# A change to a kernel

A Trainium2 kernel in raw Bass. Each change is traced through the code before it is run; then its result is given, and at the end why.

## The inputs

From the reference program:

~~~python
D_MODEL = 1024
BATCH = 1
SEQ = 256
DEPTH = 2
N_MIXERS = 2
N_A = (DEPTH + 1) // 2
N_B = DEPTH // 2
LRU_WIDTH = D_MODEL
N_LRU_BLOCKS = 4
LRU_BLOCK = LRU_WIDTH // N_LRU_BLOCKS
CONV_WIDTH = 4
LRU_C = 8.0
A_MIN = 0.9
A_MAX = 0.999
HEAD_DIM = 64
N_HEADS = D_MODEL // HEAD_DIM
Q_BLOCK = 128
D_FF = int(math.ceil(8 * D_MODEL / 3 / 256)) * 256
RMS_EPS = 1e-6
DEPTH_2 = 1
MOBA_HEADS = 8
MOBA_HEAD_DIM = 64
MOBA_BLOCK = 256
MOBA_TOPK = 3
MOBA_Q_CHUNK = 64
DIFF_HEADS = 4
DIFF_HEAD_DIM = 64
ATTN_Q_BLOCK = 128
ROPE_THETA = 10000.0
N_GROUPS = 4
EXPERTS_PER_GROUP = 8
N_EXPERTS = N_GROUPS * EXPERTS_PER_GROUP
EXPERT_TOPK = 2
D_EXPERT = 512
NORM_EPS = 1e-6
NEG_INF = -1e30
MOBA_WIDTH = MOBA_HEADS * MOBA_HEAD_DIM
DIFF_QK_WIDTH = DIFF_HEADS * 2 * DIFF_HEAD_DIM
DIFF_V_WIDTH = DIFF_HEADS * 2 * DIFF_HEAD_DIM
_SEGMENTS = (MOBA_WIDTH, MOBA_WIDTH, MOBA_WIDTH, DIFF_QK_WIDTH, DIFF_QK_WIDTH, DIFF_V_WIDTH, D_MODEL, D_MODEL)
IN_WIDTH = sum(_SEGMENTS)
def setup_inputs(seed=0):
    out = dict(first_inputs(seed))
    for name, value in second_inputs(seed + 1).items():
        if name != "x":
            out[name + "_2"] = value
    return out
def setup_inputs(seed=0):
    import zlib
    import numpy as np
    out = dict(_drawn_inputs(seed))
    spreads = {}
    factors = {'lru_gate_b': 8.0,
     'b_ada_2': 3.224,
     'norm1_g_2': 8.0,
     'lambda_q1_2': 8.0,
     'lambda_k1_2': 8.0,
     'lambda_k2_2': 8.0,
     'diff_subln_g_2': 8.0,
     'norm2_g_2': 5.242,
     'b_group_2': 7.684,
     'b_expert_2': 8.0,
     'final_g_2': 2.949}
    for name, (base, spread) in spreads.items():
        noise = np.random.default_rng([zlib.crc32(name.encode()), seed]).standard_normal(out[name].shape)
        drawn = base * np.exp(spread * noise) if base else spread * noise
        out[name] = jnp.asarray(drawn.astype(out[name].dtype))
    for name, factor in factors.items():
        out[name] = (out[name] * factor).astype(out[name].dtype)
    return out
~~~

## The kernel

This version passes the check below. Parts that the changes do not touch are left out, as marked.

~~~python
from contextlib import ExitStack
import numpy as np
import concourse.bass as bass
from concourse import mybir
F32 = mybir.dt.float32
F32R = mybir.dt.float32r
BF16 = mybir.dt.bfloat16
I32 = mybir.dt.int32
ALU = mybir.AluOpType
ACT = mybir.ActivationFunctionType
AX_X = mybir.AxisListType.X
P = 128
SEQ = 256
D = 1024
KC = D // P
TC = SEQ // P
# ... lines 17 to 20 left out
HD = 64
N_EXP, N_GRP, GRP = 32, 4, 8
D_EXP = 512
EC = D_EXP // P
SLOTS = 2 * SEQ
# ... lines 26 to 31 stand in the diff
LAM_INIT = 0.2
HALF = KC // 2
C_ID, C_AFTER, C_BEFORE, C_ONES, C_ROT, C_STICK, C_NEG = 0, 128, 256, 384, 512, 640, 1024
C_IOTA = 1408
C_ROW = C_IOTA + GRP
N_CONST = C_ROW + 1
# ... lines 38 to 43 left out
RING = [n for n in UNITS if not n.startswith("ffn")]
PLACES = 3
UNIT = 4096
FFN_UNIT = 6144
MATRIX = 4096
EXPERT = 3 * MATRIX
EXPERT_SLOTS = 3
# ... lines 51 to 68 left out
SPLIT = ["km", "vm", "qd", "kd", "vd", "gm0", "gm1", "gd0", "gd1", "pm", "pd", "out0", "out1"]
# ... lines 70 to 74 left out
ADA_GROUP = 4
ADA_EARLY = 10
def program(nc, a, mod_dram, out):
    with ExitStack() as ctx:
        def sb(name, shape, dt=F32):
            return ctx.enter_context(nc.sbuf_tensor(name, shape, dt))
        def sem(name):
            return ctx.enter_context(nc.semaphore(name))
        with (nc.sbuf_tensor("parts", [P, EXPERT], F32R) as parts, nc.sbuf_tensor("parts_f", [P, EXPERT], F32R) as parts_f,
              nc.sbuf_tensor("parts_0", [P, UNIT], F32R) as parts_0, nc.sbuf_tensor("parts_1", [P, UNIT], F32R) as parts_1,
              nc.sbuf_tensor("parts_2", [P, UNIT], F32R) as parts_2):
            pass
        wbuf = sb("wbuf", [P, EXPERT_SLOTS * EXPERT])
        ring_f = wbuf[:, 3 * MATRIX:6 * MATRIX]
        ring_a = wbuf[:, 6 * MATRIX:9 * MATRIX]
        xT = sb("xT", [P, KC, SEQ])
        with nc.sbuf_tensor("big_parts", [P, 2048 + 9728], F32R) as big_parts:
            pass
# ... lines 93 to 98 stand in the diff
            pass
        rstd = sb("rstd", [P, SEQ])
        ada = sb("ada", [P, 48])
        gain = sb("gain", [P, 2, KC])
        small = sb("small", [P, 400])
        bias36 = sb("bias36", [P, N_GRP + N_EXP])
        info = sb("info", [1, 3 * N_EXP], I32)
        turned_mod = cols[:, R_CW:R_CW + 2 * KC]
        both_parts = small[:, 324:324 + N_ROUTE]
        before_half, ones_half, mask_half = count_half[:, 0:P], count_half[:, P:2 * P], count_half[:, 2 * P:2 * P + 2 * N_EXP]
        ps = ctx.enter_context(nc.psum_tensor("ps", [P, 8, 512], F32))
        ident = cst[:, C_ID:C_ID + P]
        after = cst[:, C_AFTER:C_AFTER + P]
        before = cst[:, C_BEFORE:C_BEFORE + P]
        ones = cst[:, C_ONES:C_ONES + P]
# ... lines 114 to 119 left out
        def flat(lo, n):
            return big[:, lo:lo + n]
        def fm(lo, k=KC):
# ... lines 123 to 149 left out
        rope = flat(TMP, 512)
        rope_t = flat(TMP + 512, 512)
        rope_u = flat(TMP + 1024, 512)
        ada_place = [wbuf[:, at:at + UNIT].rearrange("p (j f) -> p j f", j=ADA_GROUP) for at in (2 * MATRIX, 3 * MATRIX + FFN_UNIT)]
        c_row = wbuf[:, 6 * MATRIX - D:6 * MATRIX]
# ... lines 155 to 182 stand in the diff
        HI_AT = (FFN_UNIT, 0)
        X_AT = (MATRIX, FFN_UNIT + MATRIX)
        x_part = [parts_f[:, at:at + KC * SEQ].rearrange("p (k t) -> p k t", k=KC) for at in X_AT]
        merged_part = x_part
        qm_part = [region.rearrange("p (k t) -> p k t", k=4) for region in (big_parts[:, WORK:WORK + 1024], parts[:, 2 * MATRIX:2 * MATRIX + 1024])]
        qd_part = [parts[:, at:at + 1024].rearrange("p (k t) -> p k t", k=4) for at in (2 * MATRIX + 1024, 2 * MATRIX + 2048)]
# ... lines 189 to 208 left out
        dve_ch, act_ch = sem("dve_ch"), sem("act_ch")
# ... lines 210 to 224 left out
            sem(n) for n in ("osq_done", "osum_done", "oroot_done", "on_ready"))
        gate_done, gate_ev = sem("gate_done"), sem("gate_ev")
        merged_ready = sem("merged_ready")
        mod_stored, mod_turned, route_sum, route_shift = (sem(n) for n in ("mod_stored", "mod_turned", "route_sum", "route_shift"))
        part_done, part_ev, row_sq, half_ms, row_rstd, logit_read, zero_ready, h2_hi, h2_lo = (
# ... lines 230 to 237 stand in the diff
        def steps(name):
            return [sem(f"{name}_first"), sem(f"{name}_more")]
        xw_ready, gu_done, silu_done, hid_done, hidT_pe, hidT_ev, down_done, y_ev, comb_ready = (
            steps(n) for n in ("xw_ready", "gu_done", "silu_done", "hid_done", "hidT_pe", "hidT_ev", "down_done", "y_ev", "comb_ready"))
        more_done = sem("more_done")
        w_hi, w_lo, in_hi, in_lo = (sem(n) for n in ("w_hi", "w_lo", "in_hi", "in_lo"))
        rows_end, rows_kept, gate_in, final_in = (sem(n) for n in ("rows_end", "rows_kept", "gate_in", "final_in"))
# ... lines 245 to 247 left out
        def unit_view(name):
            at = RING.index(name) % PLACES * UNIT
# ... lines 250 to 255 left out
        def unit_parts(name):
            k = 4 if name[0] in "po" else KC
            hi, lo = HI_AT[SPLIT.index(name) % 2], (parts_0, parts_1, parts_2)[RING.index(name) % PLACES]
# ... lines 259 to 319 left out
        gu_place = [wbuf[:, s * EXPERT:s * EXPERT + 2 * MATRIX].rearrange("p (m k f) -> p m k f", m=2, k=KC) for s in range(EXPERT_SLOTS)]
        d_place = [kf(wbuf[:, s * EXPERT + 2 * MATRIX:(s + 1) * EXPERT], EC) for s in range(EXPERT_SLOTS)]
        def window(start, w):
            at = nc.s_assert_within(start + w * WIN, 0, SLOTS, skip_runtime_bounds_check_because="w * WIN is less than the expert's slots, which end by SLOTS, or w is 0")
            return bass.ds(at, WIN)
# ... lines 325 to 329 left out
        def load_gate_up(eng, s, e):
            for m, w in enumerate(("w_gate_2", "w_up_2")):
                eng.dma_start(gu_place[s][:, m], a[w][0, bass.ds(e, 1)].rearrange("e (p k) f -> p (e k) f", k=KC)).then_inc(gu_loaded[s], 16)
        def load_down(eng, s, e):
            eng.dma_start(d_place[s], a["w_down_2"][0, bass.ds(e, 1)].rearrange("e p k f -> p (e k) f")).then_inc(d_loaded[s], 16)
        block = ctx.enter_context(nc.Block())
        @block.sync
        def _(sp):
# ... lines 338 to 373 left out
            sp.dma_start(cst[:, 0:C_ONES], a["constants"][:, 0:C_ONES]).then_inc(const_in, 16)
            sp.dma_start(cst[:, C_ROT:], a["constants"][:, C_ROT:]).then_inc(const_in, 16)
            sp.dma_start(bias36[:], a["rows"][:, 0:N_GRP + N_EXP].to_broadcast([P, N_GRP + N_EXP])).then_inc(lam_in, 16)
            sp.dma_start(small[:, 0:4 * HD], a["rows"][:, N_GRP + N_EXP:].to_broadcast([P, 4 * HD])).then_inc(lam_in, 16)
# ... lines 378 to 390 left out
            load_gate_up(sp, 0, 0)
            sp.wait_ge(h_ready, 4 * KC)
            sp.dma_start(rope, a["rope"]).then_inc(rope_in, 16)
            for name in RING[RING.index("qd"):]:
# ... lines 395 to 404 stand in the diff
                sp.wait_ge(down_done[0], e + 1)
                load_down(sp, s, e + EXPERT_SLOTS)
            sp.wait_ge(mod_stored, 48)
            sp.wait_ge(spread_pe, 2)
            for h in range(2):
                sp.dma_start(gate_tile[h * WIN:(h + 1) * WIN], mod_dram[2:3, h * 512:(h + 1) * 512].to_broadcast([WIN, 512])).then_inc(gate_in, 16)
            sp.wait_ge(info_ready, 1)
# ... lines 412 to 416 left out
            sp.wait_ge(gu_done[0], e + 1)
            for j in range(LAST_PARTS):
                ks = slice(j * KC // LAST_PARTS, (j + 1) * KC // LAST_PARTS)
                for m, w in enumerate(("w_gate_2", "w_up_2")):
                    sp.dma_start(gu_place[s][:, m, ks], a[w][0, e].rearrange("(p k) f -> p k f", k=KC)[:, ks]).then_inc(last_loaded[j], 16)
            sp.wait_ge(down_done[0], e + 1 - EXPERT_SLOTS)
            load_down(sp, s, e)
            sp.wait_ge(gu_done[0], N_EXP + 1)
            sp.dma_start(final_row.rearrange("p h f -> p (h f)"), a["final_row"].to_broadcast([P, D])).then_inc(final_in, 16)
# ... lines 426 to 429 left out
            sp.wait_ge(stored, 16 * 2 * TC)
        @block.gpsimd
        def _(pool):
            wait_used(pool, f"ffn0_{FFN_STEPS - 1}")
            pool.dma_start(c_row, a["c_2"].to_broadcast([P, D])).then_inc(c_in, 16)
# ... lines 435 to 439 left out
            for v, at in enumerate((gain[:, 1], ada[:, 24:32], ada[:, 40:48])):
                pool.dma_start(mod_dram[v].rearrange("(k p) -> p k", p=P), at, allow_slow_non_contiguous=True).then_inc(mod_stored, 16)
            pool.wait_ge(mod_stored, 48)
            pool.dma_start(turned_mod.rearrange("p (v k) -> p v k", v=2), mod_dram[0:2].rearrange("v (p k) -> p v k", k=KC)).then_inc(mod_turned, 16)
            pool.wait_ge(av_done, PAIRS)
# ... lines 445 to 471 stand in the diff
            def link(ins):
                n_chain[0] += 1
                ins.then_inc(act_ch, 1)
                act.wait_ge(act_ch, n_chain[0])
# ... lines 476 to 482 left out
            def norm_root(n):
                act.wait_ge(sum_done, n + 1)
                link(nc.scalar.activation(rstd[:], ps[:, SUM_BANK[n], 0:SEQ], ACT.Ln, scale=1.0 / D, bias=eps_col))
                nc.scalar.activation(rstd[:], rstd[:], ACT.Exp, scale=-0.5).then_inc(root_done, 1)
            def norm_shift(n, shift):
                for k in range(KC):
                    act.wait_ge(h_part, KC * (n - 3) + k + 1)
                    nc.scalar.activation(hT[:, k], hT[:, k], ACT.Identity, bias=ada[:, shift + k:shift + k + 1]).then_inc(h_ready, 1)
            def copy_pair(name, dst, func=ACT.Copy, scale=1.0):
                wait_tile(act, name)
                nc.scalar.activation(dst, bank(name), func, scale=scale).then_inc(evac_sem(name), 1)
# ... lines 494 to 502 left out
            nc.scalar.activation(small[:, 272:280], small[:, 272:280], ACT.Ln, bias=1.0).then_inc(sp8_ready, 1)
            def split_g(slot, loads):
                act.wait_ge(fi_loaded[slot], 32 * loads)
                nc.scalar.activation(fg_part[0], ffn_views(slot)[0], ACT.Copy).then_inc(fg_hi, 1)
            def split_u(slot):
                nc.scalar.activation(fu_part[0], ffn_views(slot)[1], ACT.Copy).then_inc(fu_hi, 1)
# ... lines 509 to 543 left out
            for hf in range(2):
                act.wait_ge(tanh_kept, hf + 1)
                half = tb[:, HALF * hf:HALF * hf + HALF]
                nc.scalar.activation(half, half, ACT.Sqrt).then_inc(mult_done, 1)
            def ffn_norm(n, layer):
                norm_square(n)
                norm_root(n)
                for k in range(KC):
                    act.wait_ge(h_part, KC * layer + k + 1)
                    nc.scalar.activation(h_part_of[0][:, k], hT[:, k], ACT.Copy).then_inc(fh_hi, 1)
# ... lines 554 to 639 left out
            for b in range(4):
                nc.scalar.activation(x_part[0][:, 2 * b:2 * b + 2], hT[:, 2 * b:2 * b + 2], ACT.Copy).then_inc(fh_hi, 1)
# ... lines 642 to 665 left out
            def pt_copy(u):
# ... lines 667 to 669 left out
                nc.scalar.activation(ptb[u % 2], ps[:, 2 + u % 2, 0:384], ACT.Copy).then_inc(pt_evac, 1)
            def av_copy(c):
                act.wait_ge(av_done, c + 1)
                nc.scalar.activation((qm_part[0] if c < 4 else qd)[:, c % 4], ps[:, 6 + c % 2, 0:256], ACT.Copy).then_inc(av_evac, 1)
            def gate(c):
                act.wait_ge(gate_done, c + 1)
                nc.scalar.activation((gm if c < 4 else gd)[:, 2 * (c % 4):2 * (c % 4) + 2], ps[:, c % 2, :], ACT.Tanh, scale=0.5).then_inc(gate_ev, 1)
# ... lines 677 to 698 left out
            nc.scalar.activation(sums, sums, ACT.Exp, scale=-0.5).then_inc(oroot_done, 1)
            for i in range(2):
                act.wait_ge(on_ready, i + 1)
                nc.scalar.activation(qd_part[0][:, 2 * i:2 * i + 2], qd[:, 2 * i:2 * i + 2], ACT.Copy).then_inc(in_hi, 1)
            hi_unit("out0")
            for i in range(4):
                act.wait_ge(merged_ready, i + 1)
                nc.scalar.activation(merged_part[0][:, 2 * i:2 * i + 2], gm[:, 2 * i:2 * i + 2], ACT.Copy).then_inc(in_hi, 1)
            hi_unit("out1")
            order = (0, 2, 1, 3)
            for i, q in enumerate(order):
                act.wait_ge(htok_pe, i + 1)
# ... lines 711 to 714 left out
            act.wait_ge(row_sq, 4)
            for c in range(TC):
                ins = nc.scalar.activation(small[:, 294 + c:295 + c], small[:, 289 + 2 * c:290 + 2 * c], ACT.Ln, scale=1.0 / D, bias=small[:, 292 + c:293 + c])
            link(ins)
            nc.scalar.activation(small[:, 294:296], small[:, 294:296], ACT.Exp, scale=-0.5).then_inc(row_rstd, 1)
# ... lines 720 to 727 stand in the diff
                                           bias=small[:, 96 + c:97 + c], accum_out=small[:, 110 + c:111 + c])
            ins.then_inc(gexp_done, 1)
            for q in range(4):
# ... lines 731 to 751 stand in the diff
                    act.wait_ge(more_done, before_more + w + 1)
                act_window(0, e)
            act.add_instruction(mybir.InstLoadActFuncSet(name=nc.get_next_instruction_name(), act_func_set_id=EXP_LN_TABLE, ins=[], outs=[]))
            for c in range(TC):
# ... lines 756 to 762 left out
                nc.scalar.activation(small[:, 294 + c:295 + c], small[:, 294 + c:295 + c], ACT.Exp, scale=-0.5).then_inc(fin_rstd, 1)
        @block.vector
        def _(dve):
            n_chain = [0]
            def link(ins):
                n_chain[0] += 1
                ins.then_inc(dve_ch, 1)
                dve.wait_ge(dve_ch, n_chain[0])
# ... lines 771 to 779 left out
            nc.vector.memset(ones, 1.0).then_inc(ones_ready, 1)
# ... lines 781 to 798 left out
            def subtract(lo, whole, hi, hi_sem, count, done):
                dve.wait_ge(hi_sem, count)
                nc.vector.tensor_tensor(lo, whole, hi.bitcast(F32), ALU.subtract).then_inc(done, 1)
# ... lines 802 to 888 left out
            def lo_half(name, i):
                hi, lo = (halves(v)[i] for v in unit_parts(name))
# ... lines 891 to 923 left out
            def ada_product(u, j):
                w, at = ada_place[u % 2][:, j], ADA_GROUP * u + j
# ... lines 926 to 1055 left out
            for i in range(4):
# ... lines 1057 to 1059 left out
                nc.vector.scalar_tensor_tensor(out=g2, in0=g2, scalar=1.0, in1=bank(f"ym{i}").rearrange("p (k t) -> p k t", k=2), op0=ALU.add, op1=ALU.mult).then_inc(evac_sem(f"ym{i}"), 1)
# ... lines 1061 to 1066 left out
            for i in range(4):
# ... lines 1068 to 1071 left out
                nc.vector.scalar_tensor_tensor(out=g2, in0=g2, scalar=1.0, in1=bank(f"yd{i}").rearrange("p (k t) -> p k t", k=2), op0=ALU.add, op1=ALU.mult).then_inc(evac_sem(f"yd{i}"), 1)
                wait_evac(dve, f"yd{i}")
                nc.vector.tensor_tensor(gm[:, 2 * i:2 * i + 2], gm[:, 2 * i:2 * i + 2], g2, ALU.add).then_inc(merged_ready, 1)
# ... lines 1075 to 1087 left out
            def sm(lo, n=1):
                return small[:, lo:lo + n]
# ... lines 1090 to 1095 left out
            for h in range(2):
                rows = slice(h * WIN, (h + 1) * WIN)
# ... lines 1098 to 1100 left out
            V.memset(zero_half, 0.0).then_inc(zero_ready, 1)
            dve.wait_ge(row_sq, 2)
            V.tensor_scalar(sm(292, 2), sm(288, 4).rearrange("p (c h) -> p h c", c=TC)[:, 0], 1.0 / D, EPS, ALU.mult, ALU.add).then_inc(half_ms, 1)
            dve.wait_ge(part_done, 1)
            V.tensor_copy(part_logits, ps[:, 4, 0:SEQ]).then_inc(part_ev, 1)
# ... lines 1106 to 1114 left out
            V.tensor_scalar(sm(96, 2), sm(GMAX, 2), -1.0, None, ALU.mult).then_inc(gmax_done, 1)
# ... lines 1116 to 1133 left out
            V.tensor_tensor(sm(112, 2), sm(T2, 2), sm(118, 2), ALU.subtract).then_inc(m2_ready, 1)
            first_max(own, GRP, T2, own, 116)
            for lo, chosen in ((O1, first), (O2, own)):
                ins = V.tensor_tensor(spread_out(lo), chosen.unsqueeze(2).to_broadcast([P, TC, N_GRP, GRP]), group_of, ALU.mult)
            link(ins)
            V.tensor_tensor(mask_half, sm(O1, 64), sm(O2, 64), ALU.add).then_inc(mask_ready, 1)
# ... lines 1140 to 1157 stand in the diff
            link(V.reciprocal(sm(154, 2), sm(154, 2)))
            link(V.tensor_tensor(sm(156, 2), sm(154, 2), sm(114, 2), ALU.mult))
            for i, lo in enumerate((384, 386, 154, 156)):
                for c in range(TC):
                    ins = V.tensor_scalar(spread[:, i // 2, (i % 2) * SEQ + c * P:(i % 2) * SEQ + (c + 1) * P], ident, sm(lo + c), None, ALU.mult)
            ins.then_inc(spread_ready, 1)
            link(V.tensor_tensor(sm(32, 32), sm(32, 32), sm(START, 32), ALU.subtract))
# ... lines 1165 to 1177 stand in the diff
            link(ins)
# ... lines 1179 to 1190 stand in the diff
                    ins = V.scalar_tensor_tensor(out=(comb, comb_t)[i][q], in0=slot_bc[:, i * SEQ:(i + 1) * SEQ], scalar=row_slot[:, bass.ds(at, 1)],
                                                 in1=weight_bc[:, i * SEQ:(i + 1) * SEQ], op0=ALU.is_equal, op1=ALU.mult)
                ins.then_inc(comb_ready[q], 1)
                dve.wait_ge(comb_ready[q], 2 * count + (1 if q else 2))
# ... lines 1195 to 1201 stand in the diff
                    dve.wait_ge(more_done, before_more + w + 1)
                dve_window(0, e, e)
            def add_rows(c, hf):
                at = x_tok[:, c, hf * 512:(hf + 1) * 512]
                V.tensor_tensor(at, ps[:, 4 + 2 * c + hf, :], at, ALU.add).then_inc(fin_add, 1)
            def half_mean(c):
                dve.wait_ge(fin_sq, 2 * c + 1)
                V.tensor_scalar(small[:, 292 + c:293 + c], small[:, 288 + 2 * c:289 + 2 * c], 1.0 / D, EPS, ALU.mult, ALU.add).then_inc(fin_half, 1)
# ... lines 1210 to 1218 left out
            for c in range(TC):
                dve.wait_ge(fin_rstd, c + 1)
                dve.wait_ge(fin_add, 2 * TC)
                for hf in range(2):
                    at = (slice(None), c, slice(hf * 512, (hf + 1) * 512))
                    V.scalar_tensor_tensor(out=otok[at], in0=x_tok[at], scalar=small[:, 294 + c:295 + c], in1=final_row[:, hf], op0=ALU.mult, op1=ALU.mult).then_inc(fin_ev, 1)
        @block.tensor
        def _(pe):
            mm = nc.tensor.matmul
# ... lines 1228 to 1307 left out
            def ffn(layer):
                base = layer * FFN_STEPS
                def half(w, b, wait_rows):
# ... lines 1311 to 1355 left out
            def scores(c):
# ... lines 1357 to 1362 left out
                for lo, hi, ks, q0 in ((0, 256, 0, 0), (256, 384, P, P)):
                    for h in range(2):
                        rows = slice(h * HD, (h + 1) * HD)
# ... lines 1366 to 1441 left out
            def pair_scores(c):
# ... lines 1443 to 1445 left out
                for h in range(2):
                    rows = slice(h * HD, (h + 1) * HD)
                    mm(ps[:, 4 + h, 0:128], q[rows, c4, 0:P], k[rows, c4, 0:P], start=True, stop=True)
                for h in range(2):
                    rows = slice(h * HD, (h + 1) * HD)
# ... lines 1451 to 1519 left out
            for i in range(4):
                if i == 2:
                    pe.wait_ge(route_sum, 1)
                    mm(ps[:, 7, 0:N_ROUTE], ones, small[:, 160:160 + N_ROUTE], start=True, stop=True).then_inc(route_shift, 1)
# ... lines 1524 to 1530 left out
            for b in range(4):
# ... lines 1532 to 1536 left out
                for c in range(TC):
                    for k in range(2 * b, 2 * b + 2):
                        ins = nc.tensor.transpose(ps[:, 2 * c + k // 4, (k % 4) * P:(k % 4 + 1) * P], xT[:, k, c * P:(c + 1) * P], ident)
                    if b % 2 == 1:
                        ins.then_inc(htok_pe, 1)
            pe.wait_ge(part_ev, 1)
            for c in range(TC):
# ... lines 1544 to 1581 stand in the diff
                        rows = slice(h * WIN, (h + 1) * WIN)
                        ins = mm(ps[:, 4 + 2 * c + h, :], comb[q][rows, c * P:(c + 1) * P], yE[q][rows, :], start=False, stop=stop, skip_group_check=True)
                    if stop:
                        ins.then_inc(y2_done, 1)
# ... lines 1586 to 1605 stand in the diff
                for i, j in enumerate((0, 1, 0, 1)):
                    for h in range(2):
                        ins = mm(ps[h * WIN:(h + 1) * WIN, 2, :], hidT[:, j, (i // 2) * WIN:(i // 2 + 1) * WIN], d_place[s][:, i, h * 512:(h + 1) * 512],
                                 start=(i == 0), stop=(i == EC - 1))
                ins.then_inc(down_done[q], 1)
            def expert(e, s, loads):
                def combine_previous():
                    pe.wait_ge(y_ev[0], e + 1)
                    pe.wait_ge(comb_ready[0], 2 * e + 1)
                    combine(0)
                n_more, before_more = more_windows(pe, e)
                with pe.If(n_more > 0), pe.Fori(0, n_more) as w:
                    pe.wait_ge(y_ev[0], e + 1)
                    pe_window(1, before_more + w, s, loads, lambda: None)
                    pe.wait_ge(y_ev[1], before_more + w + 1)
                    pe.wait_ge(comb_ready[1], 2 * (before_more + w) + 2)
# ... lines 1622 to 1632 stand in the diff
def constant_arrays():
    i = np.arange(P)
    table = np.zeros((P, N_CONST), np.float32)
    table[:, C_ID:C_ID + P] = np.eye(P)
    table[:, C_AFTER:C_AFTER + P] = np.where(i[:, None] >= i[None, :], -1.0, 0.0)
    table[:, C_BEFORE:C_BEFORE + P] = i[:, None] < i[None, :]
    table[:, C_ONES:C_ONES + P] = 1.0
    half = HD // 2
# ... lines 1641 to 1655 left out
    slots = np.broadcast_to(np.arange(SLOTS, dtype=np.float32), (P, SLOTS)).copy()
# ... lines 1657 to 1690 left out
~~~

## The check

Each version is built for the chip and then run in the instruction-level simulator with its race detector on. The run must end, and the outputs must be finite and agree with the reference within bounds. A version can fail by a data race, a semaphore race, a deadlock, NaN or inf, wrong values, a read of memory that it has not written, or a refusal by the build. The simulator fills memory that was never written with NaN and refuses most reads of bytes that still belong to an earlier tile.

## Change 1, to the kernel above

~~~diff
--- before.py
+++ after.py
@@ -26,6 +26,7 @@
 SC = SLOTS // P
 WIN = 64
 SLOT_PAD = SLOTS + WIN
+FIRST = 256
 EPS = 1e-6
 SCALE = HD ** -0.5
 NEG = -1e30
@@ -93,6 +94,8 @@
         with nc.sbuf_tensor("big_half", [P, 2 * (2048 + 9728)], BF16) as big_half:
             pass
         big = sb("big", [P, 2048 + 9728])
+        with nc.sbuf_tensor("cst_parts", [P, N_CONST], F32R) as cst_parts:
+            pass
         cst = sb("cst", [P, N_CONST])
         cols = sb("cols", [P, N_ROWS_A + N_ROWS_B])
         with nc.sbuf_tensor("rstd_half", [P, 2 * SEQ], BF16) as count_half:
@@ -155,28 +158,32 @@
         pbuf = [flat(TMP + 384 * i, 384) for i in range(2)]
         ptb = [flat(TMP + 768 + 384 * i, 384) for i in range(2)]
         h2tok = flat(2048, 2048).rearrange("p (c f) -> p c f", c=TC)
-        h2_part = [big_parts[:, lo:lo + 2048].rearrange("p (c f) -> p c f", c=TC) for lo in (0, 2048)]
-        pick = big_parts[:, 4096:5120].rearrange("p (c s) -> p c s", c=TC)
+        h2_low = big_parts[:, 2048:4096].rearrange("p (c f) -> p c f", c=TC)
+        h2_high = big_parts[:, 5120:5120 + KC * SLOT_PAD].rearrange("p (k s) -> p k s", k=KC)[:, :, FIRST:FIRST + TC * P]
+        pick = [region.rearrange("p (c s) -> p c s", c=TC) for region in (big_parts[:, 4096:4608], cst_parts[:, C_STICK:C_STICK + 512])]
         x_tok = xT.rearrange("p k t -> p (k t)").rearrange("p (c f) -> p c f", c=TC)
         def turned_at(rows, q):
             return rows[:, q // 2].rearrange("t (k p) -> t p k", k=KC)[:, (q % 2) * (P // 2):(q % 2 + 1) * (P // 2)]
+        def high_at(q):
+            return h2_high[:, :, q // 2 * P:(q // 2 + 1) * P].rearrange("t k p -> t p k")[:, (q % 2) * (P // 2):(q % 2 + 1) * (P // 2)]
         gate_tile = flat(10752, 512)
         final_row = wbuf[:, 2 * EXPERT:2 * EXPERT + D].rearrange("p (h f) -> p h f", h=2)
-        part_logits = flat(9728, SEQ)
-        zero_half = big_half[:, 2 * 10752:2 * 10752 + 512]
-        slot_no = flat(5120, SLOTS)
-        pick_t = flat(5632, SLOTS)
+        part_logits = flat(5120, SEQ)
+        zero_half = big_half[:, 2 * 512:2 * 512 + 512]
+        slot_no = flat(9728, SLOTS)
+        pick_t = flat(10240, FIRST)
         xs = flat(5120, KC * SLOT_PAD).rearrange("p (k s) -> p k s", k=KC)
         spread = flat(10752, 1024).rearrange("p (j t) -> p j t", j=2)
         slot_bc, weight_bc = flat(9728, 512), flat(10240, 512)
         xw = [flat(2048 + i * KC * WIN, KC * WIN).rearrange("p (k s) -> p k s", k=KC) for i in range(EXPERT_SLOTS)]
-        xw_more = flat(3584, KC * WIN).rearrange("p (k s) -> p k s", k=KC)
+        xw_more = flat(11264, KC * WIN).rearrange("p (k s) -> p k s", k=KC)
         silE, hidE = flat(4096, 256), flat(4352, 256)
+        first_silE, first_hidE = rstd[:], cst[:, C_STICK + 512:C_STICK + 768]
         hidT = flat(4608, 2 * P).rearrange("p (j s) -> p j s", j=2)
         yE = [flat(512 * q, 512) for q in range(2)]
         comb = [flat(1024 + 256 * q, SEQ) for q in range(2)]
         comb_t = [flat(1536 + 256 * q, SEQ) for q in range(2)]
-        row_slot, row_slot_t = flat(4864, SEQ // WIN * N_EXP), flat(1536, SEQ // WIN * N_EXP)
+        row_slot, row_slot_t = flat(4864, SEQ // WIN * N_EXP), flat(4608, SEQ // WIN * N_EXP)
         otok = flat(2048, 2048).rearrange("p (c f) -> p c f", c=TC)
         h2tok_square = flat(5120, 2048).rearrange("p (i f) -> p i f", i=4)
         w_route, route_t = (flat(TMP + 512 * i, KC * WIN).rearrange("p (k n) -> p k n", k=KC) for i in range(2))
@@ -230,8 +237,8 @@
             sem(n) for n in ("part_done", "part_ev", "row_sq", "half_ms", "row_rstd", "logit_read", "zero_ready", "h2_hi", "h2_lo"))
         logit_done, gexp_done, gmax_done, e2_done, m2_ready, mask_ready, pos_done = (
             sem(n) for n in ("logit_done", "gexp_done", "gmax_done", "e2_done", "m2_ready", "mask_ready", "pos_done"))
-        htok_pe, htok_ev, pick_ready, spread_ready, gather_pe, gather_ev, spread_pe, spread_ev = (
-            sem(n) for n in ("htok_pe", "htok_ev", "pick_ready", "spread_ready", "gather_pe", "gather_ev", "spread_pe", "spread_ev"))
+        htok_pe, first_gu, pick_ready, spread_ready, gather_pe, gather_ev, spread_pe, spread_ev = (
+            sem(n) for n in ("htok_pe", "first_gu", "pick_ready", "spread_ready", "gather_pe", "gather_ev", "spread_pe", "spread_ev"))
         info_ready = sem("info_ready")
         gu_loaded = [sem(f"gu_loaded{i}") for i in range(EXPERT_SLOTS)]
         d_loaded = [sem(f"d_loaded{i}") for i in range(EXPERT_SLOTS)]
@@ -395,10 +402,11 @@
                 load_unit(name)
             wait_used(sp, "pd")
             load_down(sp, 0, 0)
+            load_down(sp, 2, 2)
             wait_used(sp, "out1")
-            for e in range(1, EXPERT_SLOTS):
-                load_gate_up(sp, e, e)
-                load_down(sp, e, e)
+            load_gate_up(sp, 1, 1)
+            load_down(sp, 1, 1)
+            load_gate_up(sp, 2, 2)
             def load_next(e, s):
                 sp.wait_ge(gu_done[0], e + 1 + EXPERT_SLOTS)
                 load_gate_up(sp, s, e + EXPERT_SLOTS)
@@ -445,27 +453,30 @@
             pool.dma_start(w_route, a["w_route"].rearrange("p (k n) -> p k n", k=KC)).then_inc(route_in, 16)
             pool.wait_ge(x_ready, 4 * 6)
             pool.dma_start(slot_no, a["slot_numbers"]).then_inc(slotno_in, 16)
-            for i, q in enumerate((0, 2, 1, 3)):
-                pool.wait_ge(h2_hi, i + 1)
-                nc.gpsimd.tensor_tensor(turned_at(h2_part[1], q), turned_at(h2tok, q), turned_at(h2_part[0], q).bitcast(F32), ALU.subtract).then_inc(h2_lo, 1)
             pool.wait_ge(info_ready, 1)
+            n_more = pool.value_load(info[0:1, N_EXP:N_EXP + 1], min_val=0, max_val=SEQ // WIN - 1)
+            with pool.If(n_more > 0), pool.Fori(0, n_more) as w:
+                pool.wait_ge(gather_ev, KC)
+                pool.wait_ge(spread_pe, 2)
+                nc.gpsimd.tensor_copy(xw_more, xs[:, :, window(0, w + 1)]).then_inc(xw_ready[1], 1)
+                pool.wait_ge(more_done, w + 1)
+            pool.wait_ge(info_ready, 2)
             def expert(e, s):
                 start = start_of(pool, e)
                 n_more, before_more = more_windows(pool, e)
                 with pool.If(n_more > 0), pool.Fori(0, n_more) as w:
-                    pool.wait_ge(gather_ev, KC)
+                    pool.wait_ge(gather_ev, 2 * KC)
                     pool.wait_ge(rows_end, 1)
                     nc.gpsimd.tensor_copy(xw_more, xs[:, :, window(start, w + 1)]).then_inc(xw_ready[1], 1)
                     pool.wait_ge(more_done, before_more + w + 1)
-                pool.wait_ge(gather_ev, KC)
+                pool.wait_ge(gather_ev, 2 * KC)
                 pool.wait_ge(rows_end, 1)
                 pool.wait_ge(gu_done[0], e + 1)
                 nc.gpsimd.tensor_copy(xw[s], xs[:, :, window(start, 0)]).then_inc(xw_ready[0], 1)
-            with pool.Fori(0, N_EXP // EXPERT_SLOTS) as j:
-                for s in range(EXPERT_SLOTS):
-                    expert(EXPERT_SLOTS * j + s, s)
-            for e in range(N_EXP - N_EXP % EXPERT_SLOTS, N_EXP):
-                expert(e, e % EXPERT_SLOTS)
+            with pool.Fori(0, (N_EXP - 2) // EXPERT_SLOTS) as j:
+                for i in range(1, EXPERT_SLOTS + 1):
+                    expert(EXPERT_SLOTS * j + i, i % EXPERT_SLOTS)
+            expert(N_EXP - 1, (N_EXP - 1) % EXPERT_SLOTS)
         @block.scalar
         def _(act):
             n_chain = [0]
@@ -720,8 +731,7 @@
             act.wait_ge(row_rstd, 1)
             for i, q in enumerate(order):
                 rows, scale = ps[:, q, :].rearrange("t (p k) -> t p k", k=KC), small[:, 294 + q // 2:295 + q // 2]
-                nc.scalar.activation(turned_at(h2tok, q), rows, ACT.Identity, scale=scale)
-                nc.scalar.activation(turned_at(h2_part[0], q), rows, ACT.Identity, scale=scale).then_inc(h2_hi, 1)
+                nc.scalar.activation(high_at(q), rows, ACT.Identity, scale=scale).then_inc(h2_hi, 1)
             for c in range(TC):
                 act.wait_ge(gmax_done, 1)
                 ins = nc.scalar.activation(small[:, 100 + 4 * c:104 + 4 * c], small[:, 36 * c:36 * c + 4], ACT.Exp,
@@ -731,21 +741,32 @@
                 nc.scalar.activation(x_tok[:, q // 2, (q % 2) * 512:(q % 2 + 1) * 512], ps[:, q, :], ACT.Copy).then_inc(rows_kept, 1)
             act.wait_ge(m2_ready, 1)
             nc.scalar.activation(small[:, 114:116], small[:, 112:114], ACT.Exp).then_inc(e2_done, 1)
+            nc.scalar.activation(small[:, 388:389], ones[:, 0:1], ACT.Silu)
             act.wait_ge(mod_turned, 16)
-            for k in range(KC):
-                act.wait_ge(gather_pe, k + 1)
-                nc.scalar.activation(xs[:, k, 0:SLOTS], ps[:, k % 4, :], ACT.Identity, scale=turned_mod[:, k:k + 1],
-                                     bias=turned_mod[:, KC + k:KC + k + 1]).then_inc(gather_ev, 1)
+            def gathered(half):
+                for k in range(KC):
+                    b = (4 + k // 2, (3, 1, 2, 0)[k // 2])[half]
+                    act.wait_ge(gather_pe, KC * half + k // 2 * 2 + 2)
+                    nc.scalar.activation(xs[:, k, half * FIRST:(half + 1) * FIRST], ps[:, b, k % 2 * 256:(k % 2 + 1) * 256], ACT.Identity,
+                                         scale=turned_mod[:, k:k + 1], bias=turned_mod[:, KC + k:KC + k + 1]).then_inc(gather_ev, 1)
+            gathered(0)
+            act.wait_ge(first_gu, 1)
+            nc.scalar.activation(first_silE, ps[:, 0, 0:256], ACT.Silu).then_inc(silu_done[0], 1)
             act.wait_ge(spread_pe, 1)
-            nc.scalar.activation(slot_bc, ps[:, 0, :], ACT.Identity, bias=1.0).then_inc(spread_ev, 1)
+            nc.scalar.activation(slot_bc, ps[:, 1, :], ACT.Identity, bias=1.0).then_inc(spread_ev, 1)
             act.wait_ge(spread_pe, 2)
-            nc.scalar.activation(weight_bc, ps[:, 1, :], ACT.Copy).then_inc(spread_ev, 1)
-            act.wait_ge(info_ready, 1)
+            nc.scalar.activation(weight_bc, ps[:, 2, :], ACT.Copy).then_inc(spread_ev, 1)
             def act_window(q, count):
                 act.wait_ge(gu_done[q], count + (1 if q else 1 + EXPERT_SLOTS))
                 nc.scalar.activation(silE, ps[:, 0, 0:256], ACT.Silu).then_inc(silu_done[q], 1)
-            nc.scalar.activation(small[:, 388:389], ones[:, 0:1], ACT.Silu)
-            with act.Fori(0, N_EXP) as e:
+            act.wait_ge(info_ready, 1)
+            n_more = act.value_load(info[0:1, N_EXP:N_EXP + 1], min_val=0, max_val=SEQ // WIN - 1)
+            with act.If(n_more > 0), act.Fori(0, n_more) as w:
+                act_window(1, w)
+                act.wait_ge(more_done, w + 1)
+            gathered(1)
+            act.wait_ge(info_ready, 2)
+            with act.Fori(1, N_EXP) as e:
                 n_more, before_more = more_windows(act, e)
                 with act.If(n_more > 0), act.Fori(0, n_more) as w:
                     act_window(1, before_more + w)
@@ -1140,18 +1161,28 @@
             dve.wait_ge(gexp_done, 1)
             dve.wait_ge(pos_done, 1)
             START = 0
-            link(V.tensor_tensor_scan(sm(32, 32), cst[:, C_ONES:C_ONES + 32], ps[:, 0, 64:96], 0.0, ALU.mult, ALU.add))
-            link(V.tensor_tensor(sm(START, 32), sm(32, 32), ps[:, 0, 64:96], ALU.subtract))
+            at = ps[:, 5, :]
+            link(V.tensor_tensor_scan(sm(32, 32), cst[:, C_ONES:C_ONES + 32], at[:, 64:96], 0.0, ALU.mult, ALU.add))
+            link(V.tensor_tensor(sm(START, 32), sm(32, 32), at[:, 64:96], ALU.subtract))
             places = by_chunk(320, N_EXP)
-            link(V.tensor_tensor(places, ps[:, 0, 0:64].rearrange("p (c n) -> p c n", c=TC), sm(START, 32).unsqueeze(1).to_broadcast([P, TC, N_EXP]), ALU.add))
+            link(V.tensor_tensor(places, at[:, 0:64].rearrange("p (c n) -> p c n", c=TC), sm(START, 32).unsqueeze(1).to_broadcast([P, TC, N_EXP]), ALU.add))
             chosen = sm(O1, 128).rearrange("p (o n) -> p o n", o=2)
             link(V.tensor_tensor(chosen, chosen, sm(320, 64).unsqueeze(1).to_broadcast([P, 2, 64]), ALU.mult))
             link(V.reduce_sum(sm(384, 4), sm(O1, 128).rearrange("p (o n) -> p o n", o=4), AX_X))
             dve.wait_ge(slotno_in, 16)
-            for c in range(TC):
-                link(V.tensor_scalar(pick_t, slot_no, sm(384 + c), None, ALU.is_equal))
-                V.scalar_tensor_tensor(out=pick[:, c], in0=slot_no, scalar=sm(386 + c), in1=pick_t, op0=ALU.is_equal, op1=ALU.add).then_inc(pick_ready, 1)
-                dve.wait_ge(pick_ready, c + 1)
+            def pick_half(half):
+                for c in range(TC):
+                    slots = slot_no[:, half * FIRST:(half + 1) * FIRST]
+                    link(V.tensor_scalar(pick_t, slots, sm(384 + c), None, ALU.is_equal))
+                    V.scalar_tensor_tensor(out=pick[half][:, c], in0=slots, scalar=sm(386 + c), in1=pick_t, op0=ALU.is_equal, op1=ALU.add).then_inc(pick_ready, 1)
+                    dve.wait_ge(pick_ready, TC * half + c + 1)
+            pick_half(0)
+            for q in range(4):
+                c = q // 2
+                dve.wait_ge(h2_hi, (1, 3, 2, 4)[q])
+                dve.wait_ge(rows_kept, q + 1)
+                V.scalar_tensor_tensor(out=turned_at(h2_low, q), in0=ps[:, q, :].rearrange("t (p k) -> t p k", k=KC), scalar=small[:, 294 + c:295 + c],
+                                       in1=high_at(q).bitcast(F32), op0=ALU.mult, op1=ALU.subtract).then_inc(h2_lo, 1)
             dve.wait_ge(e2_done, 1)
             link(V.tensor_scalar(sm(154, 2), sm(114, 2), 1.0, None, ALU.add))
             link(V.tensor_tensor(sm(154, 2), sm(154, 2), sm(110, 2), ALU.mult))
@@ -1165,13 +1196,12 @@
             link(V.tensor_scalar(sm(96, 32), sm(32, 32), float(WIN), None, ALU.is_gt))
             for w in range(2, SEQ // WIN):
                 link(V.scalar_tensor_tensor(out=sm(96, 32), in0=sm(32, 32), scalar=float(w * WIN), in1=sm(96, 32), op0=ALU.is_gt, op1=ALU.add))
+            V.tensor_copy(info[:, 32:64], small[0:1, 96:128]).then_inc(info_ready, 1)
+            pick_half(1)
             link(V.tensor_tensor_scan(sm(128, 32), cst[:, C_ONES:C_ONES + 32], sm(96, 32), 0.0, ALU.mult, ALU.add))
             link(V.tensor_tensor(sm(128, 32), sm(128, 32), sm(96, 32), ALU.subtract))
             V.tensor_copy(info[:, 0:32], small[0:1, 0:32])
-            V.tensor_copy(info[:, 32:64], small[0:1, 96:128])
             V.tensor_copy(info[:, 64:96], small[0:1, 128:160]).then_inc(info_ready, 1)
-            dve.wait_ge(gather_pe, KC)
-            V.memset(xs[:, :, SLOTS:], 0.0).then_inc(rows_end, 1)
             for w in range(SEQ // WIN):
                 V.tensor_scalar(row_slot_t[:, w * N_EXP:(w + 1) * N_EXP], sm(START, 32), row_no, float(w * WIN + 1), ALU.add, ALU.add)
                 ins = V.tensor_scalar(sm(160 + w * N_EXP, 32), sm(32, 32), float(-w * WIN), row_no, ALU.add, ALU.is_gt)
@@ -1179,12 +1209,8 @@
             link(V.tensor_tensor(row_slot, row_slot_t, sm(160, 128), ALU.mult))
             V.memset(yE[0], 0.0).then_inc(y_ev[0], 1)
             V.memset(comb[0], 0.0).then_inc(comb_ready[0], 1)
-            dve.wait_ge(info_ready, 1)
-            dve.wait_ge(spread_ev, 2)
-            dve.wait_ge(gate_in, 32)
-            def dve_window(q, count, at):
-                dve.wait_ge(silu_done[q], count + 1)
-                V.tensor_tensor(hidE, silE, ps[:, 0, 256:512], ALU.mult).then_inc(hid_done[q], 1)
+            V.memset(xs[:, :, SLOTS:], 0.0).then_inc(rows_end, 1)
+            def rest_of_window(q, count, at):
                 dve.wait_ge(hidT_pe[q], count + 1)
                 V.tensor_copy(hidT, ps[:, 1, 0:2 * P].rearrange("p (j s) -> p j s", j=2)).then_inc(hidT_ev[q], 1)
                 for i in range(2):
@@ -1195,7 +1221,21 @@
                 V.tensor_tensor(comb[q], comb[q], comb_t[q], ALU.add).then_inc(comb_ready[q], 1)
                 dve.wait_ge(down_done[q], count + 1)
                 V.tensor_tensor(yE[q], ps[:, 2, :], gate_tile, ALU.mult).then_inc(y_ev[q], 1)
-            with dve.Fori(0, N_EXP) as e:
+            def dve_window(q, count, at):
+                dve.wait_ge(silu_done[q], count + 1)
+                V.tensor_tensor(hidE, silE, ps[:, 0, 256:512], ALU.mult).then_inc(hid_done[q], 1)
+                rest_of_window(q, count, at)
+            dve.wait_ge(silu_done[0], 1)
+            V.tensor_tensor(first_hidE, first_silE, ps[:, 0, 256:512], ALU.mult).then_inc(hid_done[0], 1)
+            dve.wait_ge(spread_ev, 2)
+            dve.wait_ge(gate_in, 32)
+            dve.wait_ge(info_ready, 2)
+            n_more = dve.value_load(info[0:1, N_EXP:N_EXP + 1], min_val=0, max_val=SEQ // WIN - 1)
+            with dve.If(n_more > 0), dve.Fori(0, n_more) as w:
+                dve_window(1, w, nc.s_assert_within((w + 1) * N_EXP, 0, SEQ // WIN * N_EXP - 1, skip_runtime_bounds_check_because="w + 1 is less than the windows of a whole sequence"))
+                dve.wait_ge(more_done, w + 1)
+            rest_of_window(0, 0, 0)
+            with dve.Fori(1, N_EXP) as e:
                 n_more, before_more = more_windows(dve, e)
                 with dve.If(n_more > 0), dve.Fori(0, n_more) as w:
                     dve_window(1, before_more + w, nc.s_assert_within(e + (w + 1) * N_EXP, 0, SEQ // WIN * N_EXP - 1, skip_runtime_bounds_check_because="w + 1 is less than the windows of a whole sequence"))
@@ -1544,38 +1584,46 @@
                 ins = mm(ps[:, 5, N_ROUTE * c:N_ROUTE * (c + 1)], part_logits[:, c * P:(c + 1) * P], both_parts, start=True, stop=True)
             ins.then_inc(logit_done, 1)
             pe.wait_ge(logit_read, 1)
-            pe.wait_ge(zero_ready, 1)
-            for b in range(4, 8):
-                mm(ps[:, b, :], zero_half[:, 0:P], zero_half, start=True, stop=False, skip_group_check=True)
-            pe.wait_ge(rows_kept, 4)
             pe.wait_ge(mask_ready, 1)
-            at, m0, m1 = ps[:, 0, :], mask_half[:, 0:N_EXP], mask_half[:, N_EXP:]
+            at, m0, m1 = ps[:, 5, :], mask_half[:, 0:N_EXP], mask_half[:, N_EXP:]
             mm(at[:, 0:64], before_half, mask_half, start=True, stop=False, skip_group_check=True)
             mm(at[:, 32:64], ones_half, m0, start=False, stop=True, skip_group_check=True)
             mm(at[:, 64:96], ones_half, m0, start=False, stop=False, skip_group_check=True)
             mm(at[:, 64:96], ones_half, m1, start=False, stop=True, skip_group_check=True).then_inc(pos_done, 1)
-            def gather(k, c):
-                for i, part in enumerate(h2_part):
-                    ins = mm(ps[:, k % 4, :], part[:, c, k * P:(k + 1) * P], pick[:, c], start=(c == 0 and i == 0), stop=(c == TC - 1 and i == 1))
+            def rows_high(k, c):
+                return h2_high[:, k, c * P:(c + 1) * P]
+            def rows_low(k, c):
+                return h2_low[:, c, k * P:(k + 1) * P]
+            def first_half(k):
+                return ps[:, 4 + k // 2, k % 2 * 256:(k % 2 + 1) * 256]
+            pe.wait_ge(h2_hi, 4)
+            for c in range(TC):
+                pe.wait_ge(pick_ready, c + 1)
+                for k in range(KC):
+                    mm(first_half(k), rows_high(k, c), pick[0][:, c], start=(c == 0 and k % 2 == 0), stop=False, skip_group_check=True)
+            for c in range(TC):
+                pe.wait_ge(h2_lo, 2 * c + 2)
+                for k in range(KC):
+                    ins = mm(first_half(k), rows_low(k, c), pick[0][:, c], start=False, stop=(c == TC - 1), skip_group_check=True)
+                    if c == TC - 1:
+                        ins.then_inc(gather_pe, 1)
+            def gate_up_product(k, rows, s):
+                for h in range(2):
+                    at = ps[h * WIN:(h + 1) * WIN, 0, :].rearrange("p (m f) -> p m f", m=2)
+                    ins = mm(at, rows, gu_place[s][:, :, k, h * 256:(h + 1) * 256], start=(k == 0), stop=(k == KC - 1))
                 return ins
-            pe.wait_ge(h2_lo, 4)
-            pe.wait_ge(pick_ready, 1)
-            for k in range(4):
-                gather(k, 0)
-            pe.wait_ge(pick_ready, 2)
-            for k in range(4):
-                gather(k, 1).then_inc(gather_pe, 1)
-            for k in range(4, KC):
-                pe.wait_ge(gather_ev, k - 3)
-                gather(k, 0)
-                gather(k, 1).then_inc(gather_pe, 1)
+            pe.wait_ge(rows_kept, 4)
+            pe.wait_ge(gu_loaded[0], 32)
+            for k in range(KC):
+                pe.wait_ge(gather_ev, k + 1)
+                ins = gate_up_product(k, xs[:, k, 0:WIN], 0)
+            ins.then_inc(first_gu, 1)
             pe.wait_ge(spread_ready, 1)
             for q in range(2):
-                pe.wait_ge(gather_ev, 5 + q)
-                mm(ps[:, q, :], ones, spread[:, q], start=True, stop=True).then_inc(spread_pe, 1)
-            pe.wait_ge(gather_ev, KC)
-            pe.wait_ge(spread_ev, 2)
-            pe.wait_ge(info_ready, 1)
+                mm(ps[:, 1 + q, :], ones, spread[:, q], start=True, stop=True).then_inc(spread_pe, 1)
+            pe.wait_ge(zero_ready, 1)
+            for b in range(4, 8):
+                mm(ps[:, b, :], zero_half[:, 0:P], zero_half, start=True, stop=False, skip_group_check=True)
             def combine(q, stop=False):
                 for c in range(TC):
                     for h in range(2):
@@ -1586,20 +1634,20 @@
                 return ins
             def pe_window(q, count, s, loads, between):
                 x = xw_more if q else xw[s]
-                pe.wait_ge(xw_ready[q], count + 1)
+                pe.wait_ge(xw_ready[q], count + (1 if q else 0))
                 if loads is not None:
                     pe.wait_ge(gu_loaded[s], 32 * loads)
                 for k in range(KC):
                     if loads is None and k * LAST_PARTS % KC == 0:
                         pe.wait_ge(last_loaded[k * LAST_PARTS // KC], 32)
-                    for h in range(2):
-                        at = ps[h * WIN:(h + 1) * WIN, 0, :].rearrange("p (m f) -> p m f", m=2)
-                        ins = mm(at, x[:, k], gu_place[s][:, :, k, h * 256:(h + 1) * 256], start=(k == 0), stop=(k == KC - 1))
+                    ins = gate_up_product(k, x[:, k], s)
                 ins.then_inc(gu_done[q], 1)
                 between()
+                down_part(q, count, s, loads, hidE)
+            def down_part(q, count, s, loads, hidden):
                 pe.wait_ge(hid_done[q], count + 1)
                 for j in range(2):
-                    ins = nc.tensor.transpose(ps[:, 1, j * P:(j + 1) * P], hidE[:, j * P:(j + 1) * P], ident)
+                    ins = nc.tensor.transpose(ps[:, 1, j * P:(j + 1) * P], hidden[:, j * P:(j + 1) * P], ident)
                 ins.then_inc(hidT_pe[q], 1)
                 pe.wait_ge(d_loaded[s], 16 * (N_EXP // EXPERT_SLOTS + 1 if loads is None else loads))
                 pe.wait_ge(hidT_ev[q], count + 1)
@@ -1622,11 +1670,34 @@
                     combine(1).then_inc(more_done, 1)
                 pe_window(0, e, s, loads, combine_previous)
             nc.tensor.nop().then_inc(gu_done[0], EXPERT_SLOTS)
-            with pe.Fori(0, N_EXP // EXPERT_SLOTS) as j:
-                for s in range(EXPERT_SLOTS):
-                    expert(EXPERT_SLOTS * j + s, s, j + 1)
-            for e in range(N_EXP - N_EXP % EXPERT_SLOTS, N_EXP):
-                expert(e, e % EXPERT_SLOTS, e // EXPERT_SLOTS + 1 if e < N_EXP - 1 else None)
+            pe.wait_ge(info_ready, 1)
+            n_more = pe.value_load(info[0:1, N_EXP:N_EXP + 1], min_val=0, max_val=SEQ // WIN - 1)
+            with pe.If(n_more > 0), pe.Fori(0, n_more) as w:
+                pe.wait_ge(hid_done[0], 1)
+                pe.wait_ge(spread_ev, 2)
+                pe.wait_ge(y_ev[0], 1)
+                pe_window(1, w, 0, 1, lambda: None)
+                pe.wait_ge(y_ev[1], w + 1)
+                pe.wait_ge(comb_ready[1], 2 * w + 2)
+                combine(1).then_inc(more_done, 1)
+            nc.tensor.nop().then_inc(gu_done[0], 1)
+            pe.wait_ge(pick_ready, 2 * TC)
+            for k in range(KC):
+                if k == 2:
+                    pe.wait_ge(spread_ev, 2)
+                if k == 6:
+                    pe.wait_ge(hid_done[0], 1)
+                b = (3, 1, 2, 0)[k // 2]
+                for i, (rows, c) in enumerate(((rows_high, 0), (rows_high, 1), (rows_low, 0), (rows_low, 1))):
+                    ins = mm(ps[:, b, k % 2 * 256:(k % 2 + 1) * 256], rows(k, c), pick[1][:, c], start=(i == 0), stop=(i == 3))
+                ins.then_inc(gather_pe, 1)
+            pe.wait_ge(gather_ev, 2 * KC)
+            down_part(0, 0, 0, 1, first_hidE)
+            pe.wait_ge(info_ready, 2)
+            with pe.Fori(0, (N_EXP - 2) // EXPERT_SLOTS) as j:
+                for i in range(1, EXPERT_SLOTS + 1):
+                    expert(EXPERT_SLOTS * j + i, i % EXPERT_SLOTS, j + i // EXPERT_SLOTS + 1)
+            expert(N_EXP - 1, (N_EXP - 1) % EXPERT_SLOTS, None)
             pe.wait_ge(y_ev[0], N_EXP + 1)
             pe.wait_ge(comb_ready[0], 2 * N_EXP + 1)
             combine(0, stop=True)
~~~

### Trace

1. Hunks in order.
- FIRST = 256 added. `cst_parts`, an F32R view, is entered just before `cst`.
- Layout: `h2_low` at big 2048:4096. `h2_high` is the 256:512 slot range of each `xs` row (base 5120). `pick[0]` at 4096:4608, `pick[1]` at cst 640:1152. `part_logits` 5120, `zero_half` at words 512:768, `slot_no` 9728:10240, `pick_t` 10240:10496, `xw_more` 11264:11776. `first_silE` in `rstd`, `first_hidE` at cst 1152:1408, `row_slot_t` 4608.
- `first_gu` replaces `htok_ev`.
- sp: `load_down(sp, 2, 2)` earlier.
- pool: subtraction removed; `info_ready` in two steps; extra windows of expert 0 separate; experts from 1.
- act: only the high part is written; `gathered(0)`, first silu, spreads, `gathered(1)`.
- vector: `pick_half(0)`, low parts from PSUM, `pick_half(1)` after the first `info_ready`; first hidden product.
- tensor: half gathers in banks 4-7, first gate/up in bank 0, spread in banks 1-2, zeroing of banks 4-7, second gathers in banks 3, 1, 2, 0, then down.

2. Aliased views. `h2_high` for k=0 covers 5376:5632, and `part_logits` ends at 5376. Row k of `xs` starts at 5120+576k, so slots 0:256 (first gather) and 256:512 (`h2_high`) are disjoint, and the `rows_end` memset takes 512:576. Does `gathered(0)` overwrite unread logits? It waits on `gather_pe`, raised after PE has issued and completed the logit matmuls in order. Disjoint and ordered.

3. High and low parts. Act writes q in order 0, 2, 1, 3, so q=0,1,2,3 needs `h2_hi` 1, 3, 2, 4, which is the tuple in the vector loop. `rows_kept` is raised in order 0..3 and the loop waits for q+1, so act's reads of bank q precede the vector read of it. The vector op has one PSUM tensor, one SBUF tensor and a pointer scalar, which the PSUM page's limit of one PSUM tensor input allows. PE reads `rows_low` for c=0 after `h2_lo` 2 and for c=1 after 4.

4. First gather. Each bank 4-7 holds two 256-column groups. `start=(c == 0 and k % 2 == 0)`: k=0 clears the bits of bank 4 and writes columns 0:256; k=1 starts without `first_mm` on clear bits and overwrites 256:512. That is the idiom the PSUM page in the Trainium skill allows, with disjoint columns. Bank 5 held the positions, read by the vector engine before `pick_half(0)`, and `pick_ready` 1 comes later. `gathered(0)` for k=0 waits `gather_pe` 2, for k=7 waits 8; each waits until both halves of its bank are done. Zeroing of banks 4-7 comes after PE waited for `gather_ev` 8. Ordered.

5. Bank 0 for the first gate/up: PE waits `rows_kept` 4 and `h2_lo` 4, the readers of bank 0. Spread banks 1 and 2: the same waits cover those. Second gathers use banks 3, 1, 2, 0: k=2 waits `spread_ev` 2 (banks 1, 2), k=6 waits `hid_done[0]` 1 (bank 0 read by silu and product). `gathered(1)` waits for `gather_pe` 8+2 at k=0, 16 at k=7. Consistent.

6. `zero_half` at words 512:768 overlaps `yE[1]` (512:1024). `yE[1]` is written after `down_done[1]`, later on PE than the zeroing. Earlier owners of those words are in left-out lines. `first_silE` covers `count_half`, whose matmuls precede `first_gu` on PE; ordered.

7. Now the words at 9728. `slot_no = flat(9728, SLOTS)` is 9728:10240, and `slot_bc` is `flat(9728, 512)`: the same words. `pick_t` 10240:10496 lies in `weight_bc` 10240:10752. Is the last use of `slot_no` and `pick_t` over before act writes these? Vector order: `pick_half(0)` (`pick_ready` 1, 2), low parts, the spread products with `ins.then_inc(spread_ready, 1)`, then the START subtraction, the counts with `is_gt`, `info_ready` 1, and only then `pick_half(1)`. `pick_half(1)` reads `slot_no[:, 256:512]`, words 9984:10240, and writes then reads `pick_t`, for c=0 and 1.

8. The act side: `gathered(0)`, `act.wait_ge(first_gu, 1)`, silu, `act.wait_ge(spread_pe, 1)`, write `slot_bc`; `act.wait_ge(spread_pe, 2)`, write `weight_bc`. What does `spread_pe` imply? On PE, from the first gather to the spread matmuls, the waits are `h2_hi` 4, `pick_ready` 1 and 2, `h2_lo`, `rows_kept`, `gu_loaded[0]`, `gather_ev` 1..8 and `spread_ready` 1. The latest vector event among them is `spread_ready`, which precedes `pick_half(1)`. `pe.wait_ge(pick_ready, 2 * TC)` stands after the spread matmuls, and act waits for `info_ready` 1 only after both writes; even that would not cover `pick_half(1)`. These stretches of act, vector and tensor code are printed in the hunks and in the kernel above, so no hidden wait lies between.

9. So act's `slot_bc` write is unordered with the vector read of words 9984:10240, and `weight_bc` with the `pick_t` accesses. The old code finished both picks before `spread_ready`, and PE waited `pick_ready` 2 before `gather_pe`; splitting the pick removed that cover. On a schedule where act is early, `pick[1]` would compare against broadcast slots instead of slot numbers, but the missing order itself is enough for a detector.

10. `gu_done` count. After `nop` +3, a second `nop().then_inc(gu_done[0], 1)` makes 4. `load_next(0, 0)` waits `gu_done` 4 and overwrites `gu_place[0]`, read by the first gate/up. The PSUM page warns that an increment on a nop is not a completion signal, and with `n_more` 0 no wait on that path covers those matmuls' completion for sp. A second possible race of the same kind.

11. Counts otherwise. Expert 1: pool waits `gu_done` 2 and raises `xw_ready[0]` to 1; PE waits count + 0 = 1; `gu_done` becomes 5; act waits 1+1+3 = 5; vector waits `silu_done` 2. Middle, expert 4: pool waits `gu_done` 5, after expert 1 finished with slot 1. Last, e=31: slot 1, outside the loop of 10 trips × 3 (experts 1..30). The `loads` for e=3, s=0, j=0 is 0+1+1 = 2; for e=4, j=1, s=1 it is 2. No hang appears.

12. `xw_more` 11264:11776 overlaps `spread`; pool waits `spread_pe` 2. The gate tile 10752:11264 waits likewise. Closed.

13. Weighing: the unordered reuse of words 9984:10496 between act and vector is on the straight-line path and holds for every input, ahead of the nop doubt. The forecast is a data race between the `slot_bc`/`weight_bc` writes and `pick_half(1)`.

Verdict before the run: it fails with a data race (chance of passing: 6 in 100).

### Result

The version failed with a data race.

~~~text
RaceCondition: Single-core race (core 0)
WRITE(big) without proper synchronization with prior op READ(big) which is DVE instruction #667, but this WRITE is only synchronized with DVE instructions through #658.
Prior Instruction I-2629 : DVE TensorScalarPtr wait:S[dve_ch]>=116 out=[dt.float32r@cst_parts_set+896:[[1417, 128], [1, 256]]] in=[dt.float32@big_set+9984:[[11776, 128], [1, 256]], dt.float32@small_set+387:[[400, 128], [1, 1]], dt.float32@big_set+10240:[[11776, 128], [1, 256]]] op0=AluOpType.is_equal reverse0=False op1=AluOpType.add reverse1=False apply_transpose=False is_tensor_scalar_addr=False is_scalar_tensor_tensor=True is_tensor_tensor_scan=False negate_second_output=False  update:S[pick_ready]++1
Current Instruction I-1455 : ACT Activation wait:S[spread_pe]>=1 out=[dt.float32@big_set+9728:[[11776, 128], [1, 512]]] in=[dt.float32@ps_set+512:[[4096, 128], [1, 512]], 1, 1, 0] func=ActivationFunctionType.Identity  update:S[spread_ev]++1
~~~

## Trying a fix

Steps 7 to 9 found it: I-1455 writes `slot_bc` while `pick_half(1)`, DVE #667, reads `big+9984` and `big+10240`; ACT knows DVE only through #658. ACT must wait for `pick_ready` 4, covering `weight_bc` too. Step 10's nop likewise needs completed `first_gu` products.

~~~diff
--- before.py
+++ after.py
@@ -753,4 +753,5 @@
             act.wait_ge(first_gu, 1)
             nc.scalar.activation(first_silE, ps[:, 0, 0:256], ACT.Silu).then_inc(silu_done[0], 1)
+            act.wait_ge(pick_ready, 2 * TC)
             act.wait_ge(spread_pe, 1)
             nc.scalar.activation(slot_bc, ps[:, 1, :], ACT.Identity, bias=1.0).then_inc(spread_ev, 1)
@@ -1681,4 +1682,5 @@
                 pe.wait_ge(comb_ready[1], 2 * w + 2)
                 combine(1).then_inc(more_done, 1)
+            pe.wait_ge(first_gu, 1)
             nc.tensor.nop().then_inc(gu_done[0], 1)
             pe.wait_ge(pick_ready, 2 * TC)
~~~

`pick_ready` reaches 4 on completion of the last reader of `slot_no` and `pick_t`, so both broadcast writes follow it. `pick_half(1)` waits on nothing that ACT raises after this point, so no cycle arises. `first_gu` is raised by earlier PE work and makes the refill of `gu_place[0]` safe. No count changes. The remaining risk is a fault in the later, so far unreached expert code or in left-out lines; the printed counts and overlaps there agree. Chance of passing: 83 in 100.

The patched version passed the check.

The run confirms that the reported race is gone and no other shows; the patched version was not run on a chip. The ACT wait cures the fault and gives up the overlap of the broadcast writes with `pick_half(1)`. The PE wait was not tested alone. The try's "nop likewise needs completed `first_gu` products" is false: every call of `load_next` follows `sp.wait_ge(spread_pe, 2)`, and that wait already covers those products.

## Why change 1 failed

The deciding rule is the architecture page's in the Trainium skill: engines run independently, and only semaphores order one against another. Before the change `slot_no` and `pick_t` lay at words 5120 to 6144, under `xs`, and the waits for `gather_pe` put the writes of `xs` after both picks. The change moved them to words that `slot_bc` and `weight_bc` take over, and moved the second half of the pick behind `spread_ready`, so the waits for `spread_pe` do not cover that half. A chip could be harmed too, with spoiled slot numbers giving a wrong `pick[1]` (not run).

The trace in hindsight. The forecast of the change was right, and by the real cause: steps 7 to 9 hold and decide the case. Step 9 names only the split. The move of `slot_no` and `pick_t` onto these words, listed in step 1, is the other half of the cause.

Step 10 is false in "no wait on that path covers those matmuls' completion for sp". The printed `sp.wait_ge(spread_pe, 2)` stands at the outer level after `load_next` is defined, the printed lines between hold no call of it, and step 12 relies on `spread_pe` for the gate tile. The spread matmuls follow the first gate/up on PE, and the TensorE page of the Trainium skill says that matmuls complete in program order. So this doubt closes, and the patched version's `pe.wait_ge(first_gu, 1)` adds order that was already there.

Step 6 leaves earlier owners of the words of `zero_half` to left-out lines.

To carry over. When a computation is split and its second half moves later, list the buffers that the later half still uses, at their new places, and check that every reuse of those words is ordered after that half, directly or through other waits, and not only after an event that used to come after the whole.
